# Head and tail rework: PE warm-up matmuls, a split first weight load, a reordered final load queue, and a three-piece last gate tile

A Trainium2 kernel in raw Bass, reviewed for correctness before it was run.

## The reference

~~~python
import math, functools
import jax, jax.numpy as jnp
from jax import lax
import numpy as np
D_MODEL = 1024
BATCH = 1
SEQ = 512
DEPTH = 1
DEC_BATCH = 1
DEC_SEQ = 256
PAST_LEN = 128
D_MIX = D_MODEL
D_ATT = D_MIX // 2
D_CONV = D_MIX - D_ATT
ATT_HEAD_DIM = 64
N_ATT_HEADS = D_ATT // (2 * ATT_HEAD_DIM)
N_MAPS = 2 * N_ATT_HEADS
V_HEAD_DIM = 2 * ATT_HEAD_DIM
CONV_WIDTH = 3
D_IN = 3 * D_ATT + 3 * D_CONV
Q_BLOCK = 128
NUM_BUCKETS = 32
MAX_DISTANCE = 128
N_GROUPS = 4
EXPERTS_PER_GROUP = 4
N_EXPERTS = N_GROUPS * EXPERTS_PER_GROUP
TOP_K_IN_GROUP = 2
D_EXPERT = 256
PLE_DIM = 256
EPS = 1e-6
kernel_name = "hymba_diffattn_shortconv_hmoe_encoder"
def rmsnorm(x, g):
    xf = x.astype(jnp.float32)
    y = xf * lax.rsqrt(jnp.mean(xf * xf, axis=-1, keepdims=True) + EPS)
    return (y * g.astype(jnp.float32)).astype(x.dtype)
def t5_bucket(rel):
    half = NUM_BUCKETS // 2
    max_exact = half // 2
    ret = (rel > 0).astype(jnp.int32) * half
    n = jnp.abs(rel)
    nf = jnp.maximum(n, 1).astype(jnp.float32)
    large = max_exact + (jnp.log(nf / max_exact) / math.log(MAX_DISTANCE / max_exact)
                         * (half - max_exact)).astype(jnp.int32)
    large = jnp.minimum(large, half - 1)
    return ret + jnp.where(n < max_exact, n, large)
def diff_attention(q, k, v, lam, rel_bias):
    B, _, S, d = q.shape
    nb = S // Q_BLOCK
    scale = 1.0 / math.sqrt(ATT_HEAD_DIM)
    q_blocks = q.reshape(B, N_MAPS, nb, Q_BLOCK, d).transpose(2, 0, 1, 3, 4)
    starts = jnp.arange(nb, dtype=jnp.int32) * Q_BLOCK
    k_pos = jnp.arange(S, dtype=jnp.int32)
    def one_block(args):
        qb, start = args
        q_pos = start + jnp.arange(Q_BLOCK, dtype=jnp.int32)
        bucket = t5_bucket(k_pos[None, :] - q_pos[:, None])
        bias = rel_bias[bucket].astype(jnp.float32).transpose(2, 0, 1)
        s = jnp.einsum('bhqd,bhkd->bhqk', qb, k).astype(jnp.float32) * scale + bias[None]
        p = jax.nn.softmax(s, axis=-1).reshape(B, N_ATT_HEADS, 2, Q_BLOCK, S)
        a = (p[:, :, 0] - lam * p[:, :, 1]).astype(v.dtype)
        return jnp.einsum('bhqk,bhkv->bhqv', a, v)
    o = lax.map(one_block, (q_blocks, starts))
    return o.transpose(1, 0, 3, 2, 4).reshape(B, S, N_ATT_HEADS, V_HEAD_DIM)
def short_conv3(h, w):
    hp = jnp.pad(h, ((0, 0), (1, 1), (0, 0)))
    return w[0] * hp[:, :-2] + w[1] * hp[:, 1:-1] + w[2] * hp[:, 2:]
def hier_moe(h, w_group, b_group, w_erouter, b_erouter, w_gate_up, w_down):
    B, S, D = h.shape
    t = h.reshape(B * S, D)
    g_logits = (t @ w_group + b_group).astype(jnp.float32)
    p_group = jax.nn.softmax(g_logits, axis=-1)
    g_idx = jnp.argmax(p_group, axis=-1)
    g_w = jnp.max(p_group, axis=-1)
    e_logits = (t @ w_erouter + b_erouter).astype(jnp.float32).reshape(-1, N_GROUPS, EXPERTS_PER_GROUP)
    e_sel = jnp.take_along_axis(e_logits, g_idx[:, None, None], axis=1)[:, 0]
    p_exp = jax.nn.softmax(e_sel, axis=-1)
    top_v, top_i = lax.top_k(p_exp, TOP_K_IN_GROUP)
    top_v = top_v / jnp.sum(top_v, axis=-1, keepdims=True)
    expert_id = g_idx[:, None] * EXPERTS_PER_GROUP + top_i
    combine = jnp.sum(jax.nn.one_hot(expert_id, N_EXPERTS, dtype=jnp.float32)
                      * (g_w[:, None] * top_v)[..., None], axis=1).astype(h.dtype)
    out = jnp.zeros_like(t)
    for e in range(N_EXPERTS):
        gu = t @ w_gate_up[e]
        y = (jax.nn.silu(gu[:, :D_EXPERT]) * gu[:, D_EXPERT:]) @ w_down[e]
        out = out + combine[:, e:e + 1] * y
    return out.reshape(B, S, D)
def encode(x, p, norm_mix, w_in, q_norm, k_norm, lambda_q1, lambda_k1, lambda_q2, lambda_k2,
           attn_sub_norm, conv_w, w_out, rel_bias, norm_ffn, w_group, b_group, w_erouter, b_erouter,
           w_gate_up, w_down, w_ple_proj, w_ple_gate, ple_norm):
    B, S, _ = x.shape
    for i in range(DEPTH):
        h = rmsnorm(x, norm_mix[i])
        z = h @ w_in[i]
        q, k, v, b_g, c_g, xc = jnp.split(
            z, [D_ATT, 2 * D_ATT, 3 * D_ATT, 3 * D_ATT + D_CONV, 3 * D_ATT + 2 * D_CONV], axis=-1)
        q = rmsnorm(q.reshape(B, S, N_MAPS, ATT_HEAD_DIM), q_norm[i]).transpose(0, 2, 1, 3)
        k = rmsnorm(k.reshape(B, S, N_MAPS, ATT_HEAD_DIM), k_norm[i]).transpose(0, 2, 1, 3)
        v = v.reshape(B, S, N_ATT_HEADS, V_HEAD_DIM).transpose(0, 2, 1, 3)
        lambda_init = 0.8 - 0.6 * math.exp(-0.3 * i)
        lam = (jnp.exp(jnp.sum(lambda_q1[i].astype(jnp.float32) * lambda_k1[i].astype(jnp.float32)))
               - jnp.exp(jnp.sum(lambda_q2[i].astype(jnp.float32) * lambda_k2[i].astype(jnp.float32)))
               + lambda_init)
        o_att = diff_attention(q, k, v, lam, rel_bias)
        o_att = (rmsnorm(o_att, attn_sub_norm[i]) * (1.0 - lambda_init)).reshape(B, S, D_ATT)
        o_conv = b_g * short_conv3(c_g * xc, conv_w[i])
        x = x + jnp.concatenate([o_att, o_conv], axis=-1) @ w_out[i]
        h = rmsnorm(x, norm_ffn[i])
        x = x + hier_moe(h, w_group[i], b_group[i], w_erouter[i], b_erouter[i], w_gate_up[i], w_down[i])
        e = rmsnorm(p[i] @ w_ple_proj[i], ple_norm[i])
        x = x + jax.nn.sigmoid(x @ w_ple_gate[i]) * e
    return x
def setup_inputs(seed: int = 0) -> dict:
    key = jax.random.key(seed)
    ks = jax.random.split(key, 26)
    f32 = jnp.float32
    nrm = lambda k, shape, s: jax.random.normal(k, shape, f32) * s
    gain = lambda k, shape: 1.0 + 0.02 * jax.random.normal(k, shape, f32)
    return {
        "x_prompt": nrm(ks[0], (BATCH, SEQ, D_MODEL), 1.0),
        "x_sample": nrm(ks[1], (DEC_BATCH, DEC_SEQ, D_MODEL), 1.0),
        "p_prompt": nrm(ks[2], (DEPTH, BATCH, SEQ, PLE_DIM), 1.0),
        "p_sample": nrm(ks[3], (DEPTH, DEC_BATCH, DEC_SEQ, PLE_DIM), 1.0),
        "norm_mix": gain(ks[4], (DEPTH, D_MODEL)),
        "w_in": nrm(ks[5], (DEPTH, D_MODEL, D_IN), D_MODEL ** -0.5),
        "q_norm": gain(ks[6], (DEPTH, ATT_HEAD_DIM)),
        "k_norm": gain(ks[7], (DEPTH, ATT_HEAD_DIM)),
        "lambda_q1": nrm(ks[8], (DEPTH, ATT_HEAD_DIM), 0.1),
        "lambda_k1": nrm(ks[9], (DEPTH, ATT_HEAD_DIM), 0.1),
        "lambda_q2": nrm(ks[10], (DEPTH, ATT_HEAD_DIM), 0.1),
        "lambda_k2": nrm(ks[11], (DEPTH, ATT_HEAD_DIM), 0.1),
        "attn_sub_norm": gain(ks[12], (DEPTH, V_HEAD_DIM)),
        "conv_w": nrm(ks[13], (DEPTH, CONV_WIDTH, D_CONV), CONV_WIDTH ** -0.5),
        "w_out": nrm(ks[14], (DEPTH, D_MIX, D_MODEL), D_MIX ** -0.5),
        "rel_bias": nrm(ks[15], (NUM_BUCKETS, N_MAPS), 0.1),
        "norm_ffn": gain(ks[16], (DEPTH, D_MODEL)),
        "w_group": nrm(ks[17], (DEPTH, D_MODEL, N_GROUPS), D_MODEL ** -0.5),
        "b_group": nrm(ks[18], (DEPTH, N_GROUPS), 0.01),
        "w_erouter": nrm(ks[19], (DEPTH, D_MODEL, N_EXPERTS), D_MODEL ** -0.5),
        "b_erouter": nrm(ks[20], (DEPTH, N_EXPERTS), 0.01),
        "w_gate_up": nrm(ks[21], (DEPTH, N_EXPERTS, D_MODEL, 2 * D_EXPERT), D_MODEL ** -0.5),
        "w_down": nrm(ks[22], (DEPTH, N_EXPERTS, D_EXPERT, D_MODEL), D_EXPERT ** -0.5),
        "w_ple_proj": nrm(ks[23], (DEPTH, PLE_DIM, D_MODEL), PLE_DIM ** -0.5),
        "w_ple_gate": nrm(ks[24], (DEPTH, D_MODEL, D_MODEL), D_MODEL ** -0.5),
        "ple_norm": gain(ks[25], (DEPTH, D_MODEL)),
    }
def reference(x_prompt, x_sample, p_prompt, p_sample, norm_mix, w_in, q_norm, k_norm,
              lambda_q1, lambda_k1, lambda_q2, lambda_k2, attn_sub_norm, conv_w, w_out, rel_bias,
              norm_ffn, w_group, b_group, w_erouter, b_erouter, w_gate_up, w_down,
              w_ple_proj, w_ple_gate, ple_norm):
    layer = functools.partial(
        encode, norm_mix=norm_mix, w_in=w_in, q_norm=q_norm, k_norm=k_norm,
        lambda_q1=lambda_q1, lambda_k1=lambda_k1, lambda_q2=lambda_q2, lambda_k2=lambda_k2,
        attn_sub_norm=attn_sub_norm, conv_w=conv_w, w_out=w_out, rel_bias=rel_bias,
        norm_ffn=norm_ffn, w_group=w_group, b_group=b_group, w_erouter=w_erouter,
        b_erouter=b_erouter, w_gate_up=w_gate_up, w_down=w_down,
        w_ple_proj=w_ple_proj, w_ple_gate=w_ple_gate, ple_norm=ple_norm)
    y_prompt = layer(x_prompt, p_prompt)
    y_sample = layer(x_sample, p_sample)
    return (y_prompt, y_sample)
_drawn_inputs = setup_inputs
def setup_inputs(seed=0):
    import zlib
    import numpy as np
    out = dict(_drawn_inputs(seed))
    spreads = {}
    factors = {'q_norm': 3.594,
     'k_norm': 2.901,
     'lambda_k1': 8.0,
     'lambda_q2': 8.0,
     'attn_sub_norm': 4.706,
     'norm_ffn': 2.847,
     'b_group': 6.245,
     'b_erouter': 5.25,
     'ple_norm': 7.369}
    for name, (base, spread) in spreads.items():
        noise = np.random.default_rng([zlib.crc32(name.encode()), seed]).standard_normal(out[name].shape)
        drawn = base * np.exp(spread * noise) if base else spread * noise
        out[name] = __import__('jax').numpy.asarray(drawn.astype(out[name].dtype))
    for name, factor in factors.items():
        out[name] = (out[name] * factor).astype(out[name].dtype)
    return out
~~~

## The kernel before

This version passed the check below.

Parts that the change does not touch are left out, as marked.

~~~python
from contextlib import ExitStack
import numpy as np
import concourse.bass as bass
from concourse import mybir
F32 = mybir.dt.float32
F32R = mybir.dt.float32r
F16 = mybir.dt.float16
I32 = mybir.dt.int32
U32 = mybir.dt.uint32
ALU = mybir.AluOpType
ACT = mybir.ActivationFunctionType
AX_X = mybir.AxisListType.X
P = 128
D = 1024
KD = D // P
SEQS = (512, 256)
TOK = sum(SEQS)
TILES = TOK // P
PROMPT_TILES = SEQS[0] // P
D_ATT = 512
HEADS = 4
MAPS = 2 * HEADS
HD = 64
VD = 128
BUCKETS = 32
MAX_DISTANCE = 128
G = 4
EPG = 4
E = G * EPG
DE = 256
PLE = 256
EPS = 1e-6
LAMBDA_INIT = 0.2
N = 512
ROUTES = G + E
PAIRS = 2 * TOK
OVER_TILES = PAIRS // (P + 1)
MOE_TILES = E + OVER_TILES
LOOP_TILE = E - 1
SKIP = 2048
LEVELS = TOK // P
COLS = 1 + LEVELS * E
MOE_ORDER = list(range(E))
CONV_B, X_B, GATE_B, Q_B, K_B, V_B = range(6)
IN_UNITS, OUT_UNITS, PLE_UNITS, MOE_UNITS, FIN_UNITS = 24, 8, 2, 6, 8
# ... lines 46 to 48 left out
WS = 8
RS = 6
GW = 896
REL = 1024
C_ID, C_J, C_DESC, C_D16, C_THR = 0, 128, 256, 260, 276
C_T = C_THR + LEVELS + 1
C_ONE, C_SEQ = C_T + E, C_T + 2 * E
L_IOTA, L_TOK = 0, P
L_N = L_TOK + 2 * TILES
SETS = OVER_TILES + 2
C_N = C_SEQ + SETS
# ... lines 60 to 79 left out
def build(nc, x, xT, pT, w_in, w_out, w_ple, w_moe, w_gate, w_route, gains, cols, rows, rel_bias,
          consts, counts, hot, late, zeros, y_prompt, y_sample):
    bias_dram = nc.dram_tensor("bias_table", (MAPS, REL), F32, kind="Internal").ap()
    h2_dram = nc.dram_tensor("h2_rows", (TOK, D), F32, kind="Internal").ap()
    x2_dram = nc.dram_tensor("x2_rows", (TOK, D), F32, kind="Internal").ap()
    y_dram = nc.dram_tensor("moe_rows", (PAIRS, D), F32, kind="Internal").ap()
    ctx = ExitStack()
    with ctx:
        base = 16512
        sizes = dict(W=WS * 8192, RAW=RS * 4096, A=49152, R1=12288, R2=12288, R3=12288, R4=12288,
                     TMP=8192, X=7168, S=9568)
# ... lines 91 to 102 left out
        W = sb("w_split", [P, WS, 2, 2, N], F32R, "W")
        RAW = sb("w_raw", [P, RS, 2, N], F32, "RAW")
# ... lines 105 to 176 left out
        def rt(name, *shape, dt=F32):
            n = int(np.prod(shape))
            t = sb(name, [P, *shape], dt, "X", roff[0])
            roff[0] += ((2 if dt == F16 else 4) * n + 31) // 32 * 32
            assert roff[0] <= 6720
            return t
# ... lines 183 to 186 left out
        p_t = rt("pair_t", 6, E)
        p_hot = rt("pair_hot", 6, E, dt=F16)
        p_over = rt("pair_over", 6, LEVELS - 1, E, dt=F16)
        p_rk, p_lv, p_md = (rt(n, 6) for n in ("pair_rank", "pair_level", "pair_place"))
        p_ge, p_hl = rt("pair_ge", 6, LEVELS + 1), rt("pair_hl", 6, LEVELS - 1)
        assert roff[0] <= 4864, roff[0]
        roff[0] = 6528
        r_ge = rt("r_ge", TILES, G)
        r_gs = rt("r_gs", TILES)
        r_e2 = rt("r_e2", TILES)
        cst = sm("cst", C_N)
        halves16 = sb("count_ops", [P, 2, P], F16, "S", small[0])
        small[0] += 4 * P
        gain = sb("gain_row", [P, D], F32, "S", small[0])
        goff = [0]
        def gt(name, *shape, dt=F32):
            n = int(np.prod(shape))
            t = sb(name, [P, *shape], dt, "S", small[0] + goff[0])
            goff[0] += ((2 if dt == F16 else 4) * n + 31) // 32 * 32
            assert goff[0] <= 4096
            return t
        cl = gt("late_sb", L_N)
        r_gm, r_m1, r_m2 = gt("r_gm", TILES), gt("r_m1", TILES), gt("r_m2", TILES)
        r_O = gt("r_O", 2, TILES, E)
        r_M = gt("r_M", TILES, E, dt=F16)
        r_C = gt("r_C", TILES, E, dt=F16)
        slots = gt("all_slots", COLS - 1)
        r_sc, r_lem = gt("r_sc", E), gt("r_lem", E)
        r_pen, r_top = gt("r_pen", G), gt("r_top", 1)
        t_t, t_tok = gt("tile_t", 2, E), gt("tile_tok", 2, E)
        t_hot = gt("tile_hot", 2, LEVELS, E, dt=F16)
        t_rk, t_lv, t_md = gt("tile_rank", 2), gt("tile_level", 2), gt("tile_place", 2)
        t_ge, t_hl = gt("tile_ge", 2, LEVELS + 1), gt("tile_hl", 2, LEVELS)
        t_rank_hot = gt("tile_rank_hot", 2, P, dt=F16)
        lamv = sb("lam_rows", [P, 4 * HD], F32, "TMP", 4096)
        small[0] += 4096
        colv = sm("colv", 32)
        bias_row = sm("bias_row", ROUTES)
        relb = sm("relb", MAPS)
        wr = sb("w_route_sb", [P, KD, ROUTES], F32, "S", small[0])
        small[0] += 4 * KD * ROUTES
        eps = sm("eps_t", 1)
# ... lines 229 to 244 left out
        bank = [ctx.enter_context(nc.psum_tensor(f"bank{i}", [P, N], F32)) for i in range(8)]
        def sem(name):
            return ctx.enter_context(nc.semaphore(name))
# ... lines 248 to 312 left out
        ident = cst[:, C_ID:C_ID + P]
        def tk(i):
            return slice(i * P, (i + 1) * P)
        def f(t):
            return t.bitcast(F32)
# ... lines 318 to 328 left out
                out_unit_used(eng, v0 - OUT0)
        def out_unit_used(eng, j):
            if j % 4 < 3:
                eng.wait_ge(w_used, 19 + (0, 1, 4, 5, 2, 6).index(j))
            else:
                eng.wait_ge(pe_wo, 2 * (TILES - 1) + 1 + j // 4)
        LAST = E - 1
        LATE = MOE_ORDER[LAST - 2]
        assert MOE_ORDER[LAST - 1] == LATE + 1
        PICKS = (0, 1, 2, 0, 3, 4, 5)
        PICK_OF = (0, 1, 2, 4, 5, 6)
        CONSUMED = [(1, j) for j in range(4)] + [(2, j) for j in range(4)] + [(1, 4), (1, 5)]
        for t_ in range(3, LAST + 1):
            CONSUMED += [(t_, j) for j in range(4)] + [(t_ - 1, 4), (t_ - 1, 5)]
        CONSUMED += [(LAST, 4), (LAST, 5)]
        STREAM = [u for u in CONSUMED if u[0] > 1] + [(LAST + 1, g) for g in range(FIN_UNITS)]
        AT = {u: k for k, u in enumerate(STREAM)}
        WSLOT = {(1, j): 2 + (j + 2) % 6 for j in range(6)}
        for k, u in enumerate(STREAM):
            WSLOT[u] = k if k < 2 else WSLOT[CONSUMED[k - 2]]
        def w_free(eng, unit):
            k = AT[unit]
            if k < 2:
                eng.wait_ge(pe_ple, 2 * TILES)
# ... lines 353 to 358 left out
            else:
                eng.wait_ge(pe_y, 2 * (t - 1) + j - 3)
        def moe_raw(unit):
            t, j = unit
            if j > 5:
                return more[j - 6][:], more_ld[j - 6], LAST // 3 + 1
# ... lines 365 to 369 left out
            return more[j][:], more_ld[j], (t + 1) // 3
        def moe_hi(unit, sets=None):
            src, loaded, n = moe_raw(unit)
            if sets is None:
                nc.scalar.wait_ge(loaded, 16 * n)
            else:
                nc.scalar.wait_ge(lp_ld[unit[1]], sets * 16 + 16)
            w_free(nc.scalar, unit)
            nc.scalar.activation(W[:, WSLOT[unit], 0], src, ACT.Copy).then_inc(hi_done, 1)
        def moe_lo(unit):
            nc.vector.wait_ge(hi_done, MOE0 + AT[unit] + 1)
            slot = WSLOT[unit]
            nc.vector.tensor_tensor(W[:, slot, 1], moe_raw(unit)[0], f(W[:, slot, 0]),
# ... lines 383 to 389 left out
        def split_lo(u):
            nc.vector.wait_ge(hi_done, u + 1)
            nc.vector.tensor_tensor(W[:, u % WS, 1], raw(u)[0], f(W[:, u % WS, 0]),
                                    ALU.subtract).then_inc(lo_done, 1)
        def three(out, hi, lo, whi, wlo, first, last):
            nc.tensor.matmul(out, hi, whi, start=first, stop=False)
            nc.tensor.matmul(out, lo, whi, start=False, stop=False)
# ... lines 397 to 401 left out
        TJ = {X_B: 0, GATE_B: 6, Q_B: 12, K_B: 18}
        def keys(i):
            return (0, SEQS[0]) if i < PROMPT_TILES else (SEQS[0], SEQS[1])
        ITEMS = [(0, 0), (0, 1), (1, 0), (2, 0), (3, 0), (1, 1), (2, 1), (3, 1)] + [
            (h, i) for i in range(2, TILES) for h in range(HEADS)]
        NI = len(ITEMS)
        VP = PROMPT_TILES
        V_AT = {1 + j: j for j in range(4)}
        LATE_UNITS = {2 + j: OUT0 + 4 + j for j in range(4)}
        LAST_ITEM = [max(w for w in range(NI) if ITEMS[w][1] == i) for i in range(TILES)]
        O_AT = {LAST_ITEM[i] + 2: i for i in range(TILES)}
        CONV_AT = {**{5: (0, 0), 6: (0, 1)},
                   **{9 + 4 * i + half: (i + 1, half) for i in range(4) for half in range(2)}}
        ATT_AT = {7 + 4 * i + half: (i, half) for i in range(TILES - 1) for half in range(2)}
        STAT_AT = {9 + 4 * i: i for i in range(4)}
        H2_AT = {10 + 4 * i: i for i in range(4)}
        SPLIT_AT = {7 + 4 * i: i + 1 for i in range(5)}
        PLE_BANK = ((5, 6), (1, 2), (5, 6), (1, 2), (5, 6), (3, 4))
        ROUTE_AT = {13 + 4 * i: i for i in range(3)}
        TOP_AT = {14 + 4 * i + part: (i, part) for i in range(3) for part in range(3)}
        FIRST_HI = (0, 1, 3, 2)
        block = ctx.enter_context(nc.Block())
        @block.sync
        def _(sp):
            def unit(src, u):
                dst, loaded, _ = raw(u)
                if u >= RS:
                    sp.wait_ge(lo_done, u - RS + 1)
                sp.dma_start(dst, src).then_inc(loaded, 16)
            def x_row(i):
                if i >= 3:
                    sp.wait_ge(a_xq, i - 2)
                elif i == 2:
                    sp.wait_ge(a_xh, 4)
                sp.dma_start(xrow[i % 3][:], x[tk(i)]).then_inc(xrow_ld[i % 3], 16)
            def toeplitz(h):
                src = bass.AP(bias_dram.tensor, 2 * h * REL + 1,
                              [[1, P], [REL, 2], [1, GW]])
                sp.dma_start(toep[h][:], src).then_inc(toep_ld[h], 16)
            sp.dma_start(xTr[0][:, 0], xT[0, :, 0]).then_inc(part_ld[0], 16)
            unit(w_in[0], 0)
            sp.dma_start(xTr[0][:, 1], xT[0, :, 1]).then_inc(xrow_ld[2], 16)
            for j in range(1, 4):
                sp.dma_start(xTr[j][:], xT[j]).then_inc(part_ld[j], 16)
                unit(w_in[j], j)
            for i in range(3):
                x_row(i)
            for u in range(4, PLE0):
                if u == 6:
                    for i in range(3, TILES):
                        x_row(i)
                unit(w_in[u] if u < OUT0 else w_out[u - OUT0], u)
                if u == 8:
                    sp.wait_ge(a_b, 2)
# ... lines 456 to 466 left out
            sp.wait_ge(pe_acc, 36)
            sp.dma_start(gain2[:], gains[1]).then_inc(gain2_ld, 16)
            def x_again(i):
                if i == 0:
                    sp.wait_ge(lo_done, PLE0 - 1)
                else:
                    sp.wait_ge(d_x2, 2 * i)
                sp.dma_start(xr[:], x[tk(i)]).then_inc(xr_ld, 16)
            def store_h2(i):
                if i < TILES - 1:
                    sp.wait_ge(d_h2, 2 * i + 2)
                    sp.dma_start(h2_dram[tk(i)], h2[i % 2][:]).then_inc(h_st[i % 2], 16)
                    return
                for half in range(2):
                    c = slice(half * N, (half + 1) * N)
                    sp.wait_ge(a_x2, TILES + 2 + half)
                    sp.dma_start(h2_dram[tk(i), c], h2_last[:, c]).then_inc(h_st[i % 2], 16)
            x_again(0)
            for u in range(PLE0, MOE0):
# ... lines 486 to 488 left out
            def store_x2(i):
                sp.dma_start(x2_dram[tk(i)], x2[i][:]).then_inc(x2_st, 16)
            def moe_unit(unit):
                t, j = unit
                dst, loaded, _ = moe_raw(unit)
# ... lines 494 to 497 left out
                if t > 4:
                    last_use = (t - 3, j) if j < 6 else (t - 1, j - 6)
                    sp.wait_ge(lo_done, MOE0 + AT[last_use] + 1)
                sp.dma_start(dst, src).then_inc(loaded, 16)
            for i in range(1, TILES):
                if i == TILES - 1:
# ... lines 504 to 515 left out
            for j in range(4, 6):
                sp.wait_ge(lo_done, MOE0 + j - RS + 1)
                sp.dma_start(RAW[:, (MOE0 + j) % RS], w_moe[E - 1, j]).then_inc(lp_ld[j], 16)
            store_h2(TILES - 2)
            sp.wait_ge(pe_wo, 2 * TILES - 1)
# ... lines 521 to 533 left out
            def set_unit(src, j):
                sp.dma_start(RAW[:, (MOE0 + j) % RS], src[j]).then_inc(lp_ld[j], 16)
            n = sp.value_load(trips[0:1, 0:1], min_val=1, max_val=OVER_TILES + 1)
            src = expert(0)
# ... lines 538 to 558 left out
                moe_unit((3, j))
            for j in range(2, 4):
                moe_unit((5, j))
            for j in range(4, 6):
                sp.wait_ge(pe_y, j - 3)
                moe_unit((4, j))
            for u in STREAM:
                if (u[0] > 5 or u in ((5, 4), (5, 5))) and u[0] <= LAST:
                    moe_unit(u)
            for g in range(6):
                moe_unit((LAST + 1, g))
            def x2_again(i):
                sp.wait_ge(lo_done, MOE0 + AT[(LAST - 1 if i < 4 else LAST), i] + 1)
                sp.dma_start(x2[i][:], x2_dram[tk(i)]).then_inc(room_ld[i], 16)
            def pick(q):
                i, b = PICKS[q], (q + 1) % 2
                for j, buf in ((0, ga), (1, gb)):
                    sp.dma_start(buf[b][:], y_dram[j * TOK + i * P:j * TOK + (i + 1) * P]
                                 ).then_inc(pk_ld[b], 16)
            def pick_first(half):
                c = slice(half * N, (half + 1) * N)
                for j, buf in ((0, ga), (1, gb)):
                    sp.dma_start(buf[1][:, c], y_dram[j * TOK:j * TOK + P, c]).then_inc(part_ld[half], 16)
            x2_again(0)
            x2_again(1)
            sp.wait_ge(y_st[0], 16 * 6)
            sp.wait_ge(y_st[1], 16 * 7)
            sp.wait_ge(lp_done, 1)
            sp.wait_ge(lo_done, MOE0 + AT[LAST - 1, 5] + 1)
            for half in range(2):
                pick_first(half)
            for g in range(6, FIN_UNITS):
                moe_unit((LAST + 1, g))
            for i in range(2, 4):
                x2_again(i)
            sp.wait_ge(d_hot, TILES)
            sp.dma_start(gain[:], gains[2]).then_inc(gain_ld, 16)
            sp.wait_ge(y_st[0], 16 * 7)
            sp.wait_ge(y_st[1], 16 * 8)
            pick(1)
            sp.wait_ge(pe_x3, 2)
            pick(2)
            for i in range(4, TILES):
                x2_again(i)
            sp.wait_ge(d_x3, 4)
            pick(3)
            for i in range(TILES):
                if i + 4 < len(PICKS):
                    sp.wait_ge(d_x3, 2 * (i + 3))
                    pick(i + 4)
                dst = y_prompt[tk(i)] if i < PROMPT_TILES else y_sample[tk(i - PROMPT_TILES)]
                for half in range(2):
                    c = slice(half * N, (half + 1) * N)
                    sp.wait_ge(d_out, 2 * i + half + 1)
                    sp.dma_start(dst[:, c], outb[:, c]).then_inc(o_st[half], 16)
            for half in range(2):
                sp.wait_ge(o_st[half], 16 * TILES)
        @block.gpsimd
        def _(pool):
            pool.memset(mhalf[:], -0.5).then_inc(g_sum, 1)
            pool.wait_ge(g_sum, 1)
            steps = [1]
            def inv_root(ss, n, e):
                steps[0] += 1
                pool.tensor_scalar(ss, ss, e, None, ALU.add).then_inc(g_sum, 1)
                pool.wait_ge(g_sum, steps[0])
# ... lines 625 to 656 left out
            def fetch(buf, rows_, loaded):
                pool.indirect_dma_start(buf[:], None, h2_dram,
                                        bass.IndirectOffsetOnAxis(ap=rows_, axis=0),
                                        bounds_check=TOK - 1, oob_is_err=False).then_inc(loaded, 16)
            def put(buf, rows_, stored):
                pool.indirect_dma_start(y_dram, bass.IndirectOffsetOnAxis(ap=rows_, axis=0),
                                        buf[:].rearrange("p a n -> p (a n)"), None,
                                        bounds_check=PAIRS - 1, oob_is_err=False).then_inc(stored, 16)
            def gather_x(t):
                if t > 2:
# ... lines 667 to 721 left out
        def _(act):
            act.dma_start(colv[:, 0:15 + 2 * KD], cols).then_inc(gain_ld, 16)
            def x_hi(k):
                if k == 1:
                    act.wait_ge(xrow_ld[2], 16)
                elif k % 2 == 0:
                    act.wait_ge(part_ld[k // 2], 16)
                act.activation(hTp[:, 0, k], xTr[k // 2][:, k % 2, 0:SEQS[0]], ACT.Copy,
                               scale=colv[:, 23 + k:24 + k]).then_inc(a_xh, 1)
            def x_hi_sample(k):
                act.activation(hTs[:, 0, k], xTr[k // 2][:, k % 2, SEQS[0]:TOK], ACT.Copy,
                               scale=colv[:, 23 + k:24 + k]).then_inc(a_xh, 1)
            def x_square(i):
                act.wait_ge(xrow_ld[i % 3], 16 * (i // 3 + 1 + (i % 3 == 2)))
                act.activation(xrow[i % 3][:], xrow[i % 3][:], ACT.Square, scale=D ** -0.5,
                               accum_out=x_rstd[:, i:i + 1]).then_inc(a_xq, 1)
            def table(func, c):
                act.activation(tabs[:, c:c + 1], eps[:], func)
            act.wait_ge(dch, 1)
            table(ACT.Sqrt, 0)
            act.wait_ge(gain_ld, 16)
            x_hi(0)
            act.wait_ge(raw_ld[0], 16)
            act.activation(W[:, 0, 0, 0], RAW[:, 0, 0], ACT.Copy).then_inc(a_xh, 1)
            x_hi_sample(0)
            x_hi(1)
            act.activation(W[:, 0, 0, 1], RAW[:, 0, 1], ACT.Copy).then_inc(hi_done, 1)
            x_hi_sample(1)
            for j in range(1, 4):
                for k in (2 * j, 2 * j + 1):
                    x_hi(k)
                    x_hi_sample(k)
                split_hi(j)
            act.dma_start(cst[:], consts).then_inc(c_ld, 16)
            act.dma_start(halves16[:], counts).then_inc(c_ld, 16)
            act.dma_start(lamv[:], rows[:, 0:4 * HD]).then_inc(c_ld, 16)
# ... lines 758 to 787 left out
            for b in range(6):
# ... lines 789 to 819 left out
                        v_out(i)
                        if i == 2:
                            exps(0)
                    next_unit(b, i)
                if b == CONV_B:
                    for half in range(2):
                        act.wait_ge(pe_b, half + 1)
                        act.activation(bias_sb[:, half * N:(half + 1) * N], bank[6 + half][0:MAPS],
                                       ACT.Copy, scale=-1.0).then_inc(a_b, 1)
                    act.wait_ge(dch, 3)
                    act.activation(lam[:, 0:2], lam[:, 0:2], ACT.Exp).then_inc(a_lam, 1)
            def evac_aT(w):
                nk = keys(ITEMS[w][1])[1]
                act.wait_ge(pe_at, w + 1)
                if w >= 2:
                    act.wait_ge(pe_o, w - 1)
                act.activation(aT[w % 2][:, 0:nk], bank[7][:, 0:nk], ACT.Copy).then_inc(a_at, 1)
            def o_out(w):
                h, i = ITEMS[w]
# ... lines 839 to 973 left out
            def loop_hi(i, j):
                act.wait_ge(lp_ld[j], i * 16 + 16)
                act.activation(W[:, WSLOT[1, j], 0], RAW[:, (MOE0 + j) % RS], ACT.Copy).then_inc(lp_hi, 1)
            for half in range(2):
                act.wait_ge(lp_xt, half + 1)
# ... lines 979 to 1039 left out
            def x3T_hi(i, halves=(0, 1)):
                for half in halves:
                    act.wait_ge(pe_x3, 2 * i + half + 1)
                    act.activation(x3T[i % 2][0][:, 4 * half:4 * half + 4], bank[6 + half][:].rearrange(
                        "p (k t) -> p k t", k=4), ACT.Copy).then_inc(a_x3, 1)
            act.wait_ge(pe_late, 1)
# ... lines 1046 to 1054 left out
            for half in range(2):
                x3T_hi(0, (half,))
                moe_hi((LAST + 1, 4 + half))
            for g in range(6, FIN_UNITS):
                moe_hi((LAST + 1, g))
            table(ACT.Sigmoid, 5)
            ple_square(4)
            ple_square(5)
            act.wait_ge(y_st[0], 16 * 7)
            for i in range(TILES):
                if i + 1 < TILES:
                    x3T_hi(i + 1)
                for half in range(2):
                    act.wait_ge(pe_g, 2 * i + half + 1)
                    if i >= 1:
                        act.wait_ge(d_out, 2 * (i - 1) + half + 1)
                    act.activation(sig[:, half * N:(half + 1) * N], bank[2 * (i % 2) + half][:],
                                   ACT.Sigmoid).then_inc(a_g2, 1)
        @block.vector
        def _(dve):
            steps = [0]
            def link(ins):
                steps[0] += 1
                ins.then_inc(dch, 1)
                dve.wait_ge(dch, steps[0])
            link(dve.memset(eps[:], EPS))
            def x_lo(k):
                dve.wait_ge(a_xh, 2 * k + 2 if k else 1)
                dve.scalar_tensor_tensor(out=hTp[:, 1, k], in0=xTr[k // 2][:, k % 2, 0:SEQS[0]],
                                         scalar=colv[:, 23 + k:24 + k], in1=f(hTp[:, 0, k]),
                                         op0=ALU.mult, op1=ALU.subtract).then_inc(d_xl, 1)
            def x_lo_sample(k):
                dve.wait_ge(a_xh, 2 * k + 3)
                dve.scalar_tensor_tensor(out=hTs[:, 1, k], in0=xTr[k // 2][:, k % 2, SEQS[0]:TOK],
                                         scalar=colv[:, 23 + k:24 + k], in1=f(hTs[:, 0, k]),
                                         op0=ALU.mult, op1=ALU.subtract).then_inc(d_xl, 1)
            dve.wait_ge(gain_ld, 16)
            x_lo(0)
            dve.wait_ge(a_xh, 2)
            dve.tensor_tensor(W[:, 0, 1, 0], RAW[:, 0, 0], f(W[:, 0, 0, 0]),
                              ALU.subtract).then_inc(d_xl, 1)
            x_lo_sample(0)
            x_lo(1)
            dve.wait_ge(hi_done, 1)
            dve.tensor_tensor(W[:, 0, 1, 1], RAW[:, 0, 1], f(W[:, 0, 0, 1]),
                              ALU.subtract).then_inc(lo_done, 1)
            x_lo_sample(1)
# ... lines 1102 to 1120 left out
            def gate_mul(i):
                m = TJ[GATE_B] + i
                dve.wait_ge(pe_t, m + 1)
                if i == 0:
                    dve.wait_ge(b_st, 16)
                dve.tensor_tensor(gc[i][:], tbank(m), convT[:, :, tk(i)], ALU.mult).then_inc(t_free[m % 4], 1)
            def qk_out(b, i):
                m = TJ[b] + i
# ... lines 1129 to 1272 left out
            def tile_hots(i):
# ... lines 1274 to 1287 left out
                dve.tensor_tensor(t_rank_hot[:], bc(cl[:, L_IOTA:L_IOTA + P].unsqueeze(1), [2, P]),
                                  bc(t_md[:].unsqueeze(2), [2, P]), ALU.is_equal).then_inc(d_hot, 1)
            def best(out, vals, top):
                link(dve.reduce_max(top, vals, AX_X))
# ... lines 1292 to 1387 left out
            dve.tensor_tensor(p_hots[:], bc(cl[:, L_IOTA:L_IOTA + P].unsqueeze(1), [6, P]),
                              bc(p_rk[:].unsqueeze(2), [6, P]), ALU.is_equal).then_inc(d_hot, 1)
            dve.tensor_tensor(r_ge[:], r_lg[:, :, 0:G], bc(r_gm[:].unsqueeze(2), [TILES, G]),
                              ALU.subtract).then_inc(d_lg, 1)
# ... lines 1392 to 1437 left out
            dve.tensor_tensor(q_hots[:], bc(cl[:, L_IOTA:L_IOTA + P].unsqueeze(1), [6, P]),
                              bc(p_md[:].unsqueeze(2), [6, P]), ALU.is_equal).then_inc(d_hot, 1)
            def out_xT_lo(half, t=xgT, b=1):
                return dve.tensor_tensor(t[1][:, 4 * half:4 * half + 4],
# ... lines 1442 to 1495 left out
            def late_hots():
# ... lines 1497 to 1507 left out
                for e in range(2):
                    ins = dve.tensor_scalar(late_hot[:, e * P:(e + 1) * P], cl[:, L_IOTA:L_IOTA + P],
                                            late_rank[:, e:e + 1], late_w[:, e:e + 1],
                                            ALU.is_equal, ALU.mult)
                ins.then_inc(d_hot, 1)
            for t in range(2, LAST + 1):
                if t == LAST:
# ... lines 1515 to 1561 left out
            def ple_gain(i):
                dve.wait_ge(a_ple, 2 * TILES + i + 1)
                link(dve.tensor_tensor(ple[i][:], ple[i][:], gain[:], ALU.mult))
            actT_lo(LAST)
            x3_first(0)
# ... lines 1567 to 1569 left out
            for half in range(2):
                x3T_lo(0, (half,))
                moe_lo((LAST + 1, 3 + half))
            for g in range(5, FIN_UNITS):
                moe_lo((LAST + 1, g))
            x3(1)
            x3T_lo(1)
            x3(2)
            dve.wait_ge(gain_ld, 32)
            for i in range(TILES):
                ple_gain(i)
                if i == 0:
                    x3(3)
                if i == 0:
                    dve.wait_ge(g_es, 1)
                for half in range(2):
                    c = slice(half * N, (half + 1) * N)
                    dve.wait_ge(a_g2, 2 * i + half + 1)
                    if i >= 1:
                        dve.wait_ge(o_st[half], 16 * i)
                    link(dve.scalar_tensor_tensor(out=outb[:, c], in0=sig[:, c],
                                                  scalar=e_ssq[:, i:i + 1], in1=ple[i][:, c],
                                                  op0=ALU.mult, op1=ALU.mult))
                    dve.tensor_tensor(outb[:, c], outb[:, c], x2[i][:, c],
                                      ALU.add).then_inc(d_out, 1)
                if i + 2 < TILES:
                    x3T_lo(i + 2)
                if i + 4 < len(PICKS):
                    x3(i + 4)
        @block.tensor
        def _(pe):
# ... lines 1601 to 1605 left out
            def turn_back(out, src, inc):
                for q in range(4):
                    ins = pe.matmul(out[:, q * P:(q + 1) * P], src[:, q * P:(q + 1) * P],
                                    cst[:, C_J:C_J + P], start=True, stop=True)
                ins.then_inc(inc, 1)
            def t_bank(m):
# ... lines 1612 to 1645 left out
            def out_part(i, half, ks, hi, lo):
                for k in ks:
# ... lines 1648 to 1650 left out
                    w = W[:, u % WS]
                    ins = three(bank[1 + half][:], hi[:, k % 4], lo[:, k % 4],
                                w[:, 0, k % 2], w[:, 1, k % 2], k == 0, k == KD - 1)
                    if k == KD - 1:
                        ins.then_inc(pe_wo, 1)
                    elif i == TILES - 1 and k % 2:
                        ins.then_inc(w_used, 1)
            def conv_part(i, half, ks=range(4)):
                pe.wait_ge(d_mixc, i + 1)
                if i >= 1:
                    pe.wait_ge(d_x2, 2 * (i - 1) + half + 1)
                out_part(i, half, ks, conv_hi[i % 2], conv_lo[i])
            def att_part(i, half, ks=range(4, KD)):
                pe.wait_ge(d_mix, i + 1)
                out_part(i, half, ks, *mixA[i % 2])
            for u, i, ks in ([(0, i, (k,)) for k in range(2) for i in range(TILES)]
                             + [(u, i, (2 * u, 2 * u + 1)) for u in range(1, 4) for i in range(TILES)]):
                    for k in ks:
                        if i == 0:
                            pe.wait_ge(d_xl, 2 * k + 2)
                            if k > 0:
                                pe.wait_ge(lo_done, u + 1)
                        elif i == PROMPT_TILES:
                            pe.wait_ge(d_xl, 2 * k + 3)
                        w = W[:, u]
                        h_, q = parts(i)
                        ins = three(bank[i][:], h_[:, 0, k, tk(q)], h_[:, 1, k, tk(q)],
                                    w[:, 0, k % 2], w[:, 1, k % 2], k == 0, k == KD - 1)
                    if u == 3:
                        ins.then_inc(pe_acc, 1)
# ... lines 1681 to 1683 left out
            for half in range(2):
                pe.matmul(bank[6 + half][0:MAPS], relb[0:BUCKETS, :], hot_sb[:, half * N:(half + 1) * N],
                          start=True, stop=True).then_inc(pe_b, 1)
            def project(b, i, ks):
                n = TILES * b + i
# ... lines 1689 to 1730 left out
            def router(i, b=7):
# ... lines 1732 to 1736 left out
                if 2 <= i < TILES - 1:
                    pe.wait_ge(d_hot, i - 1)
                    for j in range(2):
                        ins = pe.matmul(bank[b][:, 64:64 + LEVELS * E], t_rank_hot[:, j],
# ... lines 1741 to 1821 left out
            pe.matmul(rk, halves16[:, 1], r_C[:, late3].rearrange("p i e -> p (i e)"),
                      start=False, stop=True).then_inc(pe_rk, 1)
            ple_proj(2, (1,))
            ple_proj(3, (0,), (0,))
            pe.wait_ge(d_hot, TILES - 2)
            for c in range(6):
                ins = pe.matmul(bank[4][:, 0:E], p_hots[:, c], p_hot[:, c], start=(c == 0), stop=(c == 5))
            ins.then_inc(pe_tab, 1)
            pe.matmul(bank[3][:, 0:E], halves16[:, 1], r_M[:, TILES - 1], start=True, stop=False)
            pe.matmul(bank[3][:, 0:E], halves16[:, 1], r_C[:, TILES - 1],
                      start=False, stop=True).then_inc(pe_rk, 1)
            ple_proj(3, (0,), (1,))
            ple_proj(3, (1,))
# ... lines 1835 to 1850 left out
            turn_x(1)
            pe.wait_ge(d_hot, TILES - 1)
            pe.wait_ge(lp_dxt, 2)
            for c in range(6):
# ... lines 1855 to 1921 left out
            for t in range(1, LAST + 1):
# ... lines 1923 to 1932 left out
                if t > 1:
                    down(t - 1)
            pe.wait_ge(d_hot, TILES)
            turn(bank[7], late_hot, 2, pe_late)
            turn_act(LAST)
# ... lines 1938 to 1943 left out
            def turn_first(half):
# ... lines 1945 to 1948 left out
                for q in range(4):
                    k = slice((4 * half + q) * P, (4 * half + q + 1) * P)
                    pe.matmul(out[:, tk(q)], ga[1][:, k], ident, start=(q == 0), stop=False)
                    pe.matmul(out[:, tk(q)], yb[0][:, half, tk(q)], late_hotT[:, 0], start=False, stop=False)
                pe.wait_ge(a_y, 2 * LAST - 1 + half)
                for q in range(4):
                    ins = pe.matmul(out[:, tk(q)], yb[1][:, half, tk(q)], late_hotT[:, 1],
                                    start=False, stop=(q == 3))
                ins.then_inc(pe_x3, 1)
            def gate(i, half):
                if half == 0:
                    pe.wait_ge(d_x3t, 2 * i + (2 if i else 1))
                if i >= 2:
                    pe.wait_ge(a_g2, 2 * (i - 2) + half + 1)
                for k in range(KD):
                    g = 4 * half + k // 2
                    if i == 0 and half == 1 and k == 4:
                        turn_x3(1)
                    if i == 0 and half == 0 and k == 4:
                        pe.wait_ge(d_x3t, 2)
                    if i == 0 and k % 2 == 0:
                        pe.wait_ge(lo_done, MOE0 + AT[LAST + 1, g] + 1)
                    w = W[:, WSLOT[LAST + 1, g]]
                    ins = three(bank[2 * (i % 2) + half][:], x3T[i % 2][0][:, k], x3T[i % 2][1][:, k],
                                w[:, 0, k % 2], w[:, 1, k % 2], k == 0, k == KD - 1)
                ins.then_inc(pe_g, 1)
            for half in range(2):
                turn_first(half)
            for i in range(TILES):
                gate(i, 0)
                if i + 1 < TILES and i:
                    turn_x3(i + 1)
                gate(i, 1)
def units(w):
    k, n = w.shape
    return np.ascontiguousarray(
        w.reshape(k // 256, 2, P, n // N, N).transpose(3, 0, 2, 1, 4).reshape(-1, P, 2, N))
def kernel(**inputs):
    import concourse.bacc as _bacc
    from concourse.bass_utils import run_bass_kernel_spmd as _run
    a = {k: np.asarray(v) for k, v in inputs.items()}
    x = np.concatenate([a["x_prompt"][0], a["x_sample"][0]])
    p = np.concatenate([a["p_prompt"][0, 0], a["p_sample"][0, 0]])
    w_in = a["w_in"][0]
    order = [4, 5, 3, 0, 1, 2]
    w_in = np.concatenate([w_in[:, N * b:N * (b + 1)] for b in order], axis=1)
    gu = a["w_gate_up"][0].reshape(E, 4, 2, P, N).transpose(0, 1, 3, 2, 4)
    dn = a["w_down"][0].reshape(E, 2, P, 2, N).transpose(0, 3, 2, 1, 4)
    conv = a["conv_w"][0].reshape(3, 4, P).transpose(2, 0, 1).reshape(P, 12)
    cst, hot, late = constants()
    data = {
        "x": x,
        "xT": x.T.reshape(4, 2, P, TOK).transpose(0, 2, 1, 3),
        "pT": p.T.reshape(2, P, TOK).transpose(1, 0, 2),
        "w_in": units(w_in),
        "w_out": units(np.roll(a["w_out"][0], D_ATT, axis=0)),
        "w_ple": units(a["w_ple_proj"][0]),
# ... lines 2006 to 2027 left out
    for name, arr in data.items():
        arr = np.ascontiguousarray(arr)
        arrays[f"in_{name}"] = arr
        args[name] = nc.dram_tensor(f"in_{name}", arr.shape, mybir.dt.from_np(arr.dtype),
                                    kind="ExternalInput").ap()
    for name, s in (("y_prompt", SEQS[0]), ("y_sample", SEQS[1])):
        args[name] = nc.dram_tensor(f"out_{name}", (s, D), F32, kind="ExternalOutput").ap()
# ... lines 2035 to 2039 left out
~~~

## The change

The change shortens both ends of the kernel. At the head, ten zero matmuls raise the PE clock, the first weight unit arrives as two half loads, and the first product starts as soon as each operand is split. At the tail, the sync queue moves the first MoE picks ahead of loads needed later. The last token tile's gate is cut into three column pieces, so that sigmoid, multiply and store finish sooner after the last matmul.

~~~diff
--- before.py
+++ after.py
@@ -197,8 +197,9 @@
         cst = sm("cst", C_N)
         halves16 = sb("count_ops", [P, 2, P], F16, "S", small[0])
         small[0] += 4 * P
         gain = sb("gain_row", [P, D], F32, "S", small[0])
+        warm = sb("warm_ops", [P, 5 * P], F16, "S", small[0])
         goff = [0]
         def gt(name, *shape, dt=F32):
             n = int(np.prod(shape))
             t = sb(name, [P, *shape], dt, "S", small[0] + goff[0])
@@ -334,8 +335,10 @@
                 eng.wait_ge(pe_wo, 2 * (TILES - 1) + 1 + j // 4)
         LAST = E - 1
         LATE = MOE_ORDER[LAST - 2]
         assert MOE_ORDER[LAST - 1] == LATE + 1
+        PIECES = [((2 * (i % 2), 0, N), (2 * (i % 2) + 1, N, D)) for i in range(TILES - 1)] + [
+            ((2, 0, N), (3, N, N + N // 2), (1, N + N // 2, D))]
         PICKS = (0, 1, 2, 0, 3, 4, 5)
         PICK_OF = (0, 1, 2, 4, 5, 6)
         CONSUMED = [(1, j) for j in range(4)] + [(2, j) for j in range(4)] + [(1, 4), (1, 5)]
         for t_ in range(3, LAST + 1):
@@ -438,9 +441,10 @@
                 src = bass.AP(bias_dram.tensor, 2 * h * REL + 1,
                               [[1, P], [REL, 2], [1, GW]])
                 sp.dma_start(toep[h][:], src).then_inc(toep_ld[h], 16)
             sp.dma_start(xTr[0][:, 0], xT[0, :, 0]).then_inc(part_ld[0], 16)
-            unit(w_in[0], 0)
+            sp.dma_start(RAW[:, 0, 0], w_in[0][:, 0]).then_inc(raw_ld[0], 16)
+            sp.dma_start(RAW[:, 0, 1], w_in[0][:, 1]).then_inc(xrow_ld[1], 16)
             sp.dma_start(xTr[0][:, 1], xT[0, :, 1]).then_inc(xrow_ld[2], 16)
             for j in range(1, 4):
                 sp.dma_start(xTr[j][:], xT[j]).then_inc(part_ld[j], 16)
                 unit(w_in[j], j)
@@ -564,9 +568,9 @@
                 moe_unit((4, j))
             for u in STREAM:
                 if (u[0] > 5 or u in ((5, 4), (5, 5))) and u[0] <= LAST:
                     moe_unit(u)
-            for g in range(6):
+            for g in range(4):
                 moe_unit((LAST + 1, g))
             def x2_again(i):
                 sp.wait_ge(lo_done, MOE0 + AT[(LAST - 1 if i < 4 else LAST), i] + 1)
                 sp.dma_start(x2[i][:], x2_dram[tk(i)]).then_inc(room_ld[i], 16)
@@ -579,41 +583,39 @@
                 c = slice(half * N, (half + 1) * N)
                 for j, buf in ((0, ga), (1, gb)):
                     sp.dma_start(buf[1][:, c], y_dram[j * TOK:j * TOK + P, c]).then_inc(part_ld[half], 16)
             x2_again(0)
-            x2_again(1)
             sp.wait_ge(y_st[0], 16 * 6)
             sp.wait_ge(y_st[1], 16 * 7)
             sp.wait_ge(lp_done, 1)
             sp.wait_ge(lo_done, MOE0 + AT[LAST - 1, 5] + 1)
             for half in range(2):
                 pick_first(half)
-            for g in range(6, FIN_UNITS):
+            for g in range(4, FIN_UNITS):
                 moe_unit((LAST + 1, g))
-            for i in range(2, 4):
-                x2_again(i)
-            sp.wait_ge(d_hot, TILES)
-            sp.dma_start(gain[:], gains[2]).then_inc(gain_ld, 16)
+            x2_again(1)
             sp.wait_ge(y_st[0], 16 * 7)
             sp.wait_ge(y_st[1], 16 * 8)
             pick(1)
+            x2_again(2)
             sp.wait_ge(pe_x3, 2)
             pick(2)
-            for i in range(4, TILES):
+            sp.wait_ge(d_hot, TILES)
+            sp.dma_start(gain[:], gains[2]).then_inc(gain_ld, 16)
+            for i in range(3, TILES):
                 x2_again(i)
             sp.wait_ge(d_x3, 4)
             pick(3)
             for i in range(TILES):
                 if i + 4 < len(PICKS):
                     sp.wait_ge(d_x3, 2 * (i + 3))
                     pick(i + 4)
                 dst = y_prompt[tk(i)] if i < PROMPT_TILES else y_sample[tk(i - PROMPT_TILES)]
-                for half in range(2):
-                    c = slice(half * N, (half + 1) * N)
-                    sp.wait_ge(d_out, 2 * i + half + 1)
-                    sp.dma_start(dst[:, c], outb[:, c]).then_inc(o_st[half], 16)
-            for half in range(2):
-                sp.wait_ge(o_st[half], 16 * TILES)
+                for q, (_, c0, c1) in enumerate(PIECES[i]):
+                    sp.wait_ge(d_out, 2 * i + q + 1)
+                    sp.dma_start(dst[:, c0:c1], outb[:, c0:c1]).then_inc(o_st[c0 // N], 16)
+            sp.wait_ge(o_st[0], 16 * TILES)
+            sp.wait_ge(o_st[1], 16 * (TILES + 1))
         @block.gpsimd
         def _(pool):
             pool.memset(mhalf[:], -0.5).then_inc(g_sum, 1)
             pool.wait_ge(g_sum, 1)
@@ -731,9 +733,9 @@
             def x_hi_sample(k):
                 act.activation(hTs[:, 0, k], xTr[k // 2][:, k % 2, SEQS[0]:TOK], ACT.Copy,
                                scale=colv[:, 23 + k:24 + k]).then_inc(a_xh, 1)
             def x_square(i):
-                act.wait_ge(xrow_ld[i % 3], 16 * (i // 3 + 1 + (i % 3 == 2)))
+                act.wait_ge(xrow_ld[i % 3], 16 * (i // 3 + 1 + (i % 3 > 0)))
                 act.activation(xrow[i % 3][:], xrow[i % 3][:], ACT.Square, scale=D ** -0.5,
                                accum_out=x_rstd[:, i:i + 1]).then_inc(a_xq, 1)
             def table(func, c):
                 act.activation(tabs[:, c:c + 1], eps[:], func)
@@ -744,8 +746,9 @@
             act.wait_ge(raw_ld[0], 16)
             act.activation(W[:, 0, 0, 0], RAW[:, 0, 0], ACT.Copy).then_inc(a_xh, 1)
             x_hi_sample(0)
             x_hi(1)
+            act.wait_ge(xrow_ld[1], 16)
             act.activation(W[:, 0, 0, 1], RAW[:, 0, 1], ACT.Copy).then_inc(hi_done, 1)
             x_hi_sample(1)
             for j in range(1, 4):
                 for k in (2 * j, 2 * j + 1):
@@ -825,9 +828,9 @@
                     for half in range(2):
                         act.wait_ge(pe_b, half + 1)
                         act.activation(bias_sb[:, half * N:(half + 1) * N], bank[6 + half][0:MAPS],
                                        ACT.Copy, scale=-1.0).then_inc(a_b, 1)
-                    act.wait_ge(dch, 3)
+                    act.wait_ge(dch, 4)
                     act.activation(lam[:, 0:2], lam[:, 0:2], ACT.Exp).then_inc(a_lam, 1)
             def evac_aT(w):
                 nk = keys(ITEMS[w][1])[1]
                 act.wait_ge(pe_at, w + 1)
@@ -1063,22 +1066,22 @@
             act.wait_ge(y_st[0], 16 * 7)
             for i in range(TILES):
                 if i + 1 < TILES:
                     x3T_hi(i + 1)
-                for half in range(2):
-                    act.wait_ge(pe_g, 2 * i + half + 1)
+                for q, (b, c0, c1) in enumerate(PIECES[i]):
+                    act.wait_ge(pe_g, 2 * i + q + 1)
                     if i >= 1:
-                        act.wait_ge(d_out, 2 * (i - 1) + half + 1)
-                    act.activation(sig[:, half * N:(half + 1) * N], bank[2 * (i % 2) + half][:],
-                                   ACT.Sigmoid).then_inc(a_g2, 1)
+                        act.wait_ge(d_out, 2 * (i - 1) + c0 // N + 1)
+                    act.activation(sig[:, c0:c1], bank[b][:, 0:c1 - c0], ACT.Sigmoid).then_inc(a_g2, 1)
         @block.vector
         def _(dve):
             steps = [0]
             def link(ins):
                 steps[0] += 1
                 ins.then_inc(dch, 1)
                 dve.wait_ge(dch, steps[0])
             link(dve.memset(eps[:], EPS))
+            link(dve.memset(warm[:], 0.0))
             def x_lo(k):
                 dve.wait_ge(a_xh, 2 * k + 2 if k else 1)
                 dve.scalar_tensor_tensor(out=hTp[:, 1, k], in0=xTr[k // 2][:, k % 2, 0:SEQS[0]],
                                          scalar=colv[:, 23 + k:24 + k], in1=f(hTp[:, 0, k]),
@@ -1581,13 +1584,13 @@
                 if i == 0:
                     x3(3)
                 if i == 0:
                     dve.wait_ge(g_es, 1)
-                for half in range(2):
-                    c = slice(half * N, (half + 1) * N)
-                    dve.wait_ge(a_g2, 2 * i + half + 1)
+                for q, (_, c0, c1) in enumerate(PIECES[i]):
+                    c = slice(c0, c1)
+                    dve.wait_ge(a_g2, 2 * i + q + 1)
                     if i >= 1:
-                        dve.wait_ge(o_st[half], 16 * i)
+                        dve.wait_ge(o_st[c0 // N], 16 * i)
                     link(dve.scalar_tensor_tensor(out=outb[:, c], in0=sig[:, c],
                                                   scalar=e_ssq[:, i:i + 1], in1=ple[i][:, c],
                                                   op0=ALU.mult, op1=ALU.mult))
                     dve.tensor_tensor(outb[:, c], outb[:, c], x2[i][:, c],
@@ -1662,11 +1665,23 @@
                 out_part(i, half, ks, conv_hi[i % 2], conv_lo[i])
             def att_part(i, half, ks=range(4, KD)):
                 pe.wait_ge(d_mix, i + 1)
                 out_part(i, half, ks, *mixA[i % 2])
+            pe.wait_ge(dch, 2)
+            for _ in range(10):
+                pe.matmul(bank[7][:], warm[:, 0:P], warm[:, P:5 * P], start=True, stop=True)
+            w = W[:, 0]
+            pe.wait_ge(a_xh, 2)
+            pe.matmul(bank[0][:], hTp[:, 0, 0, tk(0)], w[:, 0, 0], start=True, stop=False)
+            pe.wait_ge(d_xl, 1)
+            pe.matmul(bank[0][:], hTp[:, 1, 0, tk(0)], w[:, 0, 0], start=False, stop=False)
+            pe.wait_ge(d_xl, 2)
+            pe.matmul(bank[0][:], hTp[:, 0, 0, tk(0)], w[:, 1, 0], start=False, stop=False)
             for u, i, ks in ([(0, i, (k,)) for k in range(2) for i in range(TILES)]
                              + [(u, i, (2 * u, 2 * u + 1)) for u in range(1, 4) for i in range(TILES)]):
                     for k in ks:
+                        if i == k == 0:
+                            continue
                         if i == 0:
                             pe.wait_ge(d_xl, 2 * k + 2)
                             if k > 0:
                                 pe.wait_ge(lo_done, u + 1)
@@ -1954,13 +1969,15 @@
                 for q in range(4):
                     ins = pe.matmul(out[:, tk(q)], yb[1][:, half, tk(q)], late_hotT[:, 1],
                                     start=False, stop=(q == 3))
                 ins.then_inc(pe_x3, 1)
-            def gate(i, half):
+            def gate(i, q):
+                b, c0, c1 = PIECES[i][q]
+                half, c = c0 // N, slice(c0 % N, c0 % N + c1 - c0)
                 if half == 0:
                     pe.wait_ge(d_x3t, 2 * i + (2 if i else 1))
                 if i >= 2:
-                    pe.wait_ge(a_g2, 2 * (i - 2) + half + 1)
+                    pe.wait_ge(a_g2, 2 * (i - 2) + q + 1)
                 for k in range(KD):
                     g = 4 * half + k // 2
                     if i == 0 and half == 1 and k == 4:
                         turn_x3(1)
@@ -1968,18 +1985,19 @@
                         pe.wait_ge(d_x3t, 2)
                     if i == 0 and k % 2 == 0:
                         pe.wait_ge(lo_done, MOE0 + AT[LAST + 1, g] + 1)
                     w = W[:, WSLOT[LAST + 1, g]]
-                    ins = three(bank[2 * (i % 2) + half][:], x3T[i % 2][0][:, k], x3T[i % 2][1][:, k],
-                                w[:, 0, k % 2], w[:, 1, k % 2], k == 0, k == KD - 1)
+                    ins = three(bank[b][:, 0:c1 - c0], x3T[i % 2][0][:, k], x3T[i % 2][1][:, k],
+                                w[:, 0, k % 2, c], w[:, 1, k % 2, c], k == 0, k == KD - 1)
                 ins.then_inc(pe_g, 1)
             for half in range(2):
                 turn_first(half)
             for i in range(TILES):
                 gate(i, 0)
                 if i + 1 < TILES and i:
                     turn_x3(i + 1)
-                gate(i, 1)
+                for q in range(1, len(PIECES[i])):
+                    gate(i, q)
 def units(w):
     k, n = w.shape
     return np.ascontiguousarray(
         w.reshape(k // 256, 2, P, n // N, N).transpose(3, 0, 2, 1, 4).reshape(-1, P, 2, N))
~~~

## The check

The check is the build for the chip, then a run in the instruction-level simulator with its race detector on. The run must end, and the outputs must be finite and agree with the reference within bounds. The ways it can end:

A. it passes
B. a data race: two accesses to the same memory (SBUF, PSUM or DRAM) that nothing orders, a PSUM bank conflict among them
C. a semaphore race: a wait that different increments can meet, or an increment or clear that is not ordered with a wait and can change what the wait sees
D. deadlock or hang: instructions wait on each other for ever, whether the build finds the cycle, the simulator stops, or the run times out
E. NaN or inf turns up in an output or on the way
F. wrong values: finite, but they differ from the reference by more than the check allows
G. a read of memory that was never written or still holds another tile's data, or an access out of bounds
H. the build refuses the kernel: no space, an operand or instruction that the hardware rules do not allow, or a check of the builder such as low-precision accumulation
I. the chip stops the program with an error

## The review, before the run

**Split first load (least trust).** `RAW[:, 0, 1]` now increments `xrow_ld[1]` by 16. ACT reads that half after `act.wait_ge(xrow_ld[1], 16)`.

`x_row(1)` increments the same semaphore by 16. In `x_row`, only `i >= 3` and `i == 2` wait, so `x_row(0)` and `x_row(1)` are issued with no wait. Units 1 to 3 do not wait either, because `u < RS`. Both DMAs on `xrow_ld[1]` can therefore be in flight before ACT passes its wait.

The Trainium skill's DMA page says that DMAs from one issuing engine do not complete in FIFO order, and that two in flight on one semaphore can satisfy a wait before the first has fully landed.

The older reuse of `xrow_ld[2]` is protected. `x_row(2)` waits for `a_xh` 4, which is `x_hi(1)`, the reader that waited for `xrow_ld[2]`. The new reuse has no such wait; `hi_done >= 1` before `x_row(1)` would supply it. The changed count in `x_square` (32 for i=1, 48 for i=4) is right, but it does not order the first wait.

**Last gate tile, bank 1.** `PIECES[5]` puts its third piece in bank 1. Tile 4 used banks 0 and 1, and ACT reads bank 1 in its piece (4,1). `a_g2` reaches 9 after (4,0) and 10 after (4,1).

`gate(5, 2)` waits for `2 * (i - 2) + q + 1` = 9, one short. The `d_x3t` wait of 12 comes from `x3T_lo(5)`, which DVE issues at the end of its iteration 3, so it does not cover (4,1). Nothing visible orders the PE write of bank 1 after that read. The 48 matmuls of (5,0) and (5,1) make an actual overlap unlikely, but a happens-before check should object. This is the second fault, and it comes at the end of the run.

**Other last-tile counts.**
- `pe_g`, `a_g2` and `d_out` each end at 13, and the waits `2 * i + q + 1` match.
- `sig` reuse at i=5 waits for `d_out` 9, 10 and 10, which is correct for each half.
- `o_st[1]` gets 7 stores and is waited to `16 * (TILES + 1)`. The DVE waits stay at 80.
- The weight slices are 0:256 and 256:512 of the second half, with outputs 256 wide. This is safe.

**Warm-up.** `warm` takes 1280 bytes at the offset of `gain` and of the `gt` tiles, inside 4096. DVE writes it and PE waits for `dch` 2. The ten matmuls start and stop in bank 7, and later PE users start afresh. The load of `cl` over those bytes is not shown. It needs to be ordered after PE's reads, and the early ACT loads that are shown do not touch it.

**`dch` shift.** The additional `link` moves the lambda wait from 3 to 4, which is done. `act.wait_ge(dch, 1)` still means `eps`. No other shown numeric wait needs a change.

**First product.** `a_xh` 2 covers the high activation and high weight. `d_xl` 1 covers the low activation and `d_xl` 2 the low weight. Only the first matmul has `start=True`, and the loop skips exactly `i == k == 0`. Tile 4 still waits for `d_xl` 3. The numerics are unchanged.

**Sync tail order.** Units 4 and 5 of the final weights now follow `pick_first`. ACT converts them only after `x3T_hi(0, ...)`, so no cycle forms. `x2_again(1)` precedes `pick(1)`, and `x2_again(2)` precedes `pick(2)`. `gain` still waits for `d_hot` TILES, and `ple_gain` comes only after `x3(2)`. `pick(3)` waits for `d_x3` 4, which needs only tiles 0 and 1. No deadlock is found.

**Build.** Operand dtypes, bank widths and alignment look legal.

The values would probably be right in an ordinary run. The semaphore fault lies at the head of the program, before the bank 1 access.

Chances: A 9%, B 30%, C 54%, D 2%, E 1%, F 1%, G 1%, H 1%, I 1%.

Forecast: C.

## The result

The version failed with a data race.

~~~text
PsumBankConflict: PSUM bank conflict (core 0): PE WRITE(bank1) and the earlier Activation READ(bank1) both use PSUM bank 1, partitions 0-31, and nothing orders them: the earlier instruction is Activation instruction #515 and engine PE is only synchronized with Activation instructions through #514. Two engines may not access one 2048-byte PSUM bank within the same 32-partition quadrant at the same time, reads included and whether or not their bytes overlap (here partitions 0-127 on Activation and 0-127 on PE): the bank is one single-ported RAM per partition and the hardware does not arbitrate. On trn2 the NEFF runs to completion and NRT reports TRAINIUM_NC_ERROR_TYPE_PSUM_COLLISION (NRT_EXEC_COMPLETED_WITH_ERR, code 1004), a colliding read can return corrupted data and a colliding Activation or DVE write is mostly dropped; measured for every pairing of a PE write, an Activation read or write and a DVE read or write in one block, clean across quadrants and across banks. Order the two with a semaphore wait, or put them on different banks. (neuron-cc's scheduler fences such pairs, in a pass concourse does not run; Tile serializes the accesses to each PSUM bank.)
Prior Instruction I-2358 : ACT Activation wait:S[dve_out]>=8 out=[dt.float32@sig_182_set+512:[[1024, 128], [1, 512]]] in=[dt.float32@bank1_set:[[512, 128], [1, 512]], 0, 1, 0] func=ActivationFunctionType.Sigmoid  update:S[act_sigmoid]++1
Current Instruction I-7417 :  PE Matmult wait:S[act_sigmoid]>=9 out=[dt.float32@bank1_set:[[512, 128], [1, 256]]] in=[dt.float32r@w_split_49_set+8448:[[16384, 128], [1, 256]], dt.float32r@x3T1_0_180_set:[[1024, 128], [1, 128]]] start_tensor_calc=True stop_tensor_calc=False tile_size=(128, 128) tile_position=(0, 0) 
~~~

## The repair

A later version passed the same check. Against the failing version:

~~~diff
--- before.py
+++ after.py
@@ -1970,19 +1970,19 @@
                     ins = pe.matmul(out[:, tk(q)], yb[1][:, half, tk(q)], late_hotT[:, 1],
                                     start=False, stop=(q == 3))
                 ins.then_inc(pe_x3, 1)
             def gate(i, q):
                 b, c0, c1 = PIECES[i][q]
                 half, c = c0 // N, slice(c0 % N, c0 % N + c1 - c0)
                 if half == 0:
                     pe.wait_ge(d_x3t, 2 * i + (2 if i else 1))
                 if i >= 2:
-                    pe.wait_ge(a_g2, 2 * (i - 2) + q + 1)
+                    pe.wait_ge(a_g2, 2 * (i - 1) + 2 if q == 2 else 2 * (i - 2) + q + 1)
                 for k in range(KD):
                     g = 4 * half + k // 2
                     if i == 0 and half == 1 and k == 4:
                         turn_x3(1)
                     if i == 0 and half == 0 and k == 4:
                         pe.wait_ge(d_x3t, 2)
                     if i == 0 and k % 2 == 0:
                         pe.wait_ge(lo_done, MOE0 + AT[LAST + 1, g] + 1)
                     w = W[:, WSLOT[LAST + 1, g]]
~~~

## Why

**The fault.** `PIECES` gives the last tile a third piece, `(1, N + N // 2, D)`, which goes into bank 1. Tile 5 otherwise uses banks 2 and 3. Banks 0 and 1 belong to the even tiles, so the last reader of bank 1 is the second piece of tile 4.

`gate` guards bank reuse with `pe.wait_ge(a_g2, 2 * (i - 2) + q + 1)`. That formula assumes that piece q of tile i takes the bank of piece q of tile i-2. It holds for q = 0 and q = 1. At i = 5 it gives 7 and 8, the two sigmoids of tile 3, which read banks 2 and 3.

For q = 2 it gives 2·3 + 2 + 1 = 9. ACT raises `a_g2` once per sigmoid: eight for tiles 0 to 3, the ninth for (4,0), the tenth for (4,1). The ninth read bank 0 and the tenth read bank 1. The wait is therefore one short, on a count that tracks a different bank.

**The message fits.** The prior ACT instruction writes `sig_182_set+512`, 512 wide, from bank 1, and waits for `dve_out` 8. That is `2 * (i - 1) + c0 // N + 1` at i = 4 and c0 = 512, so it is (4,1). The PE instruction writes 256 columns of bank 1 from `x3T1_0` with `act_sigmoid>=9` and `start_tensor_calc=True`. That is `gate(5, 2)` at k = 0. ACT runs (4,0) directly before (4,1), which matches "only synchronized with Activation instructions through #514" against #515.

No other shown wait helps. The `d_x3t` wait at i = 5 leads back to `x3T_hi(5)`, which ACT issues at the top of its trip i = 4, ahead of both sigmoids of tile 4. DVE's trip i = 3, which ends with `x3T_lo(5)`, waits for `a_g2` only up to 8.

**The repair.** One line changes: `2 * (i - 1) + 2 if q == 2 else 2 * (i - 2) + q + 1`. Only tile 5 has q = 2, so the new value is 10, the increment of the sigmoid that read bank 1. PE now starts the piece only after that read has completed. This cures the fault; it does not merely silence the check.

It adds no cycle. ACT's (4,1) needs `pe_g` 10, which PE gives at the end of `gate(4, 1)`, before any piece of tile 5. It also needs `d_out` 8, which comes from tile 3. The waits for q = 0 and q = 1 keep their values.

**What is unrelated.** The split first load, the warm-up matmuls, the hand-placed first product, the sync queue order and the store counts are untouched by the repair, and the repaired version passed. That includes `xrow_ld[1]`, shared by the half load of unit 0 and `x_row(1)`.

**Not settled.** The report does not say whether the two accesses overlapped in simulated time; it says that nothing orders them. Nor does the passing run settle whether the sharing of `xrow_ld[1]` is safe on a chip; it shows only that this check accepts it.

## On a chip

It could do harm: the Trainium skill's PSUM page reports that a TensorE write meeting a ScalarE read in one bank and quadrant raises a collision error (status 1004) and mostly gives the reader wrong data. If ACT fell far enough behind, PE could also overwrite bank 1 before the sigmoid of (4,1) read it, which follows from the code. Whether 48 matmuls of lead always hide this was not run on a chip.

## The review in hindsight

The review named the cause with the right numbers: `gate(5, 2)` waits for 9, the reader of bank 1 is the tenth increment, and the `d_x3t` wait does not cover it. It then chose another letter.

The step that went wrong is "The semaphore fault lies at the head of the program, before the bank 1 access." It took for granted that the check would reject two DMAs of one queue sharing `xrow_ld[1]`. The repaired version keeps those lines and passed.

The concern had ground in the DMA page's warning about two transfers in flight on one semaphore, and no shown line orders `x_row(1)` after ACT's wait. Nothing shown, however, told how this check judges increments from one queue. The bank case needed no such assumption: `PIECES`, the `a_g2` count and the rule that two engines may not touch one bank and quadrant at once were all in view. Of two suspicions, that one was closed by arithmetic and should have carried the forecast. Ranking them by place in the program gave the weight to the less certain one.

The remaining safe findings, such as the `pe_g`, `a_g2` and `d_out` totals of 13 and the absence of a cycle in the sync queue, agree with the repaired run.

## What to carry to other kernels

When a loop's last trip gets an additional piece placed in a different PSUM bank, recompute the reuse wait for that piece from the bank's actual last reader. An index formula written for a two-tile rotation can return a plausible count that tracks another bank. List per bank the reader and the increment number it posts, then compare that number with the writer's wait. A long run of matmuls in between is not an order: the race detector rejected this pair although 48 matmuls of tile 5 stand before the write.
